# Two-layer trunk of parallel attention, state-space mixing and squared-ReLU MLP

A Trainium2 kernel in Tile, and a series of changes to it. Each change is traced through the code, then its result is given.

The kernel plans both layers as numbered steps: `slots` holds the projection matmuls of a step, `steps` its other work, and `need` places the load, high half and low half of each weight block a fixed number of steps ahead of its matmuls, unless `early` is given or `pull` moves it. Weights and activations are split into a high and a low part, and each projection forms three products in a PSUM bank of tag `acc`, `yav` or `tmp`. ScalarE evacuates banks and applies the activation functions, VectorE does the subtractions, taps, masks and gates, GpSimd issues the parameter loads, and the sync queue loads the weights. Tiles of one tag share a fixed number of slots, 31 for `u` and 4 for `y`, which are handed out in code order and come back after the last reader. Data dependencies on the tiles order the engines, so the step numbers decide program order and slot order.

## The inputs

The reference program's inputs, by name, type and shape:

~~~text
x: float32 [1, 256, 1024]
positions: int32 [1, 256]
ln1_g: float32 [2, 1024]
ln1_b: float32 [2, 1024]
w_in: float32 [2, 1024, 11296]
conv_w: float32 [2, 4, 4096]
conv_b: float32 [2, 4096]
dt_bias: float32 [2, 32]
a_log: float32 [2, 32]
d_skip: float32 [2, 32]
ssm_norm_w: float32 [2, 2048]
w_attn_proj: float32 [2, 1024, 1024]
w_ssm_proj: float32 [2, 2048, 1024]
w_out: float32 [2, 1024, 1024]
ln2_g: float32 [2, 1024]
ln2_b: float32 [2, 1024]
w_up: float32 [2, 1024, 4096]
w_down: float32 [2, 4096, 1024]
~~~

## The kernel

This version passes the check below. Parts that the changes do not touch are left out, as marked.

~~~python
import math
from collections import defaultdict
from contextlib import ExitStack
import numpy as np
import concourse.bass as bass
import concourse.tile as tile
from concourse import mybir
from concourse._compat import with_exitstack
F32 = mybir.dt.float32
F32R = mybir.dt.float32r
I32 = mybir.dt.int32
AF = mybir.ActivationFunctionType
OP = mybir.AluOpType
D = 1024
S = 256
DEPTH = 2
ALPHA = float(np.float32((2 * DEPTH) ** 0.25))
EPS = 1e-5
NEG = -1.0e30
KD = D // 128
CHUNK = 512
NP = 32 * 5 + 16 + 16
HALVES = 185
HALF = 1024
KF = 32
SLOTS = 370
LATE = 79
U_BUFS = 31
Y_BUFS = 4
LOAD_AHEAD = 8
LOW_AHEAD = 4
START = -10
WARM = 10
SS0, SS_STRIDE = 72, 6.75
SS_AT = tuple(int(SS0 + SS_STRIDE * (2 * g + 1)) + 6 for g in range(8))
AT_S = (98, 111, 118, 125, 132, 138, 145, 152)
AT_V = (111, 125, 132, 138, 145, 152, 159, 165)
def _bcast_rows(ap, offset, n):
    return bass.AP(tensor=ap.tensor, offset=ap.offset + offset, ap=[[0, 128], [1, n]])
def _two_pi_pieces(n, bits):
    rest = 2.0 * math.pi
    out = []
    for _ in range(n):
        if rest == 0.0:
            break
# ... lines 46 to 49 left out
        rest -= p
    return out
@with_exitstack
def trunk(ctx: ExitStack, tc: tile.TileContext, x, xT, pos, w, pch, hp, lnp, out):
    nc = tc.nc
    PSUM = bass.MemoryType.PSUM
    consts = ctx.enter_context(tc.tile_pool(name="consts", bufs=1))
    sb = ctx.enter_context(tc.tile_pool(name="sb", bufs=1))
    ps = ctx.enter_context(tc.tile_pool(name="ps", bufs=1, space=PSUM))
    dram = ctx.enter_context(tc.tile_pool(name="dram", bufs=1, space=bass.MemoryType.DRAM))
# ... lines 60 to 65 left out
    W = {}
    def at(s, fn, *a, **k):
        steps[int(s)].append(lambda: fn(*a, **k))
    busy = set()
    def res(s):
        s = int(s)
        while s in busy:
            s += 1
        busy.add(s)
        return s
    def u_tile(name, dt=F32, shape=(128, 2, CHUNK)):
        return sb.tile(list(shape), dt, name=name, tag="u", bufs=U_BUFS)
    def new_acc(name):
        return ps.tile([128, CHUNK], F32, name=name, tag="acc", bufs=4)
    def new_yav(name):
        return ps.tile([128, CHUNK], F32, name=name, tag="yav", bufs=2)
    def new_tmp(name):
        return ps.tile([128, CHUNK], F32, name=name, tag="tmp", bufs=2)
    raws = {}
    HALVED = ((0, 0), (0, 1), (0, 2))
    def pieces(key, only=None):
        if key not in HALVED:
            return (slice(0, HALF),)
        both = (slice(0, 512), slice(512, HALF))
        return both if only is None else both[only:only + 1]
    def load_half(key, only=None):
        L, h = key
        if key not in raws:
            raws[key] = u_tile(f"raw{L}_{h}", shape=(128, HALF))
        for c in (slice(0, HALF),) if only is None else pieces(key, only):
            nc.sync.dma_start(out=raws[key][:, c], in_=w[L * HALVES + h, :, c])
    def high_half(key, only=None):
        L, h = key
        if key not in W:
            W[key] = u_tile(f"whi{L}_{h}", F32R, (128, HALF))
        for c in pieces(key, only):
            nc.scalar.copy(out=W[key][:, c], in_=raws[key][:, c])
    def low_half(key):
        L, h = key
        lo = u_tile(f"wlo{L}_{h}", F32R, (128, HALF))
        raw = raws.pop(key)
        for c in pieces(key):
            nc.vector.tensor_tensor(out=lo[:, c], in0=raw[:, c], in1=W[key][:, c].bitcast(F32), op=OP.subtract)
        W[key] = (W[key], lo)
    def need(L, h, s, early=None):
        low = s - LOW_AHEAD if early is None else early
        lows[low].append((L, h))
        highs[low - 2].append((L, h))
        loads[low - 2 - LOAD_AHEAD].append((L, h))
    def mm3(o, xh, xl, wh, wl, first, last):
        nc.tensor.matmul(o, xh, wh, start=first, stop=False)
        nc.tensor.matmul(o, xh, wl, start=False, stop=False)
        nc.tensor.matmul(o, xl, wh, start=False, stop=last)
    def cols(base, L, h0, src, alloc, nk=KD, outer_from=None, quiet=False):
        g = {}
        outer_from = nk if outer_from is None else outer_from
        def slot(pairs):
            if "o" not in g:
                g["o"] = alloc()
            for low in range(2):
                for t, k in pairs:
                    wt, c = W[L, h0 + k // 2][low], (k % 2) * CHUNK
                    xh, xl, kk = src(k)
                    for j, x in enumerate((xh, xl)[:2 - low]):
                        nc.tensor.matmul(g["o"][t], x[:, kk, t * 128:t * 128 + 128], wt[:, c:c + CHUNK],
                                         start=(k == 0 and not low and not j), stop=(k == nk - 1 and low == 1))
        s = base
        for k in range(0, outer_from):
            if k % 2 == 0:
                need(L, h0 + k // 2, s)
            slots[s] = (slot, [(0, k), (1, k)])
            s += 1
        for t in range(2):
            for k in range(outer_from, nk, 2):
                if t == 0:
                    need(L, h0 + k // 2, s, base - 12 + k if quiet else None)
                slots[s] = (slot, [(t, k), (t, k + 1)])
                s += 1
        return g
    def acc_pair(name):
        def f():
            f.tile = [new_acc(name + "a"), new_acc(name + "b")]
            return f.tile
        return f
    def yav_pair(name):
        def f():
            f.tile = [new_yav(name + "a"), new_yav(name + "b")]
            return f.tile
        return f
    def rows(base, L, h0, k0, accs, src, outer=False):
        def one(t, n, k):
            wh, wl = W[L, h0 + k - k0]
            xh, xl, kk = src(k)
            mm3(accs()[n, t], xh[:, kk, t * 128:t * 128 + 128], xl[:, kk, t * 128:t * 128 + 128],
                wh[:, n * CHUNK:n * CHUNK + CHUNK], wl[:, n * CHUNK:n * CHUNK + CHUNK], k == 0, k == KF - 1)
        def slot(todo):
            for a in todo:
                one(*a)
# ... lines 164 to 177 left out
    ident = consts.tile([128, 128], F32, name="ident")
# ... lines 179 to 181 left out
    cmask = consts.tile([128, 384], F32, name="cmask")
    amask = consts.tile([128, 256], F32, name="amask")
    mhalf = consts.tile([128, 8], F32, name="mhalf")
    ones = consts.tile([128, 128], F32R, name="ones")
# ... lines 186 to 199 left out
    x_tok = consts.tile([128, 2, D], F32, name="x_tok")
    def new_x(name):
        both = sb.tile([128, KD, 2, S], F32R, name=name, tag="xhl", bufs=1)
        return both[:, :, 0, :], both[:, :, 1, :], both
    X = {}
    X[0] = new_x("x0")
    xraw = {}
    def load_x(j):
        a, n = ((0, 1), (1, 1), (2, 2), (4, 2), (6, 2))[j]
        t = u_tile(f"xraw{j}", shape=(128, n, S))
        nc.sync.dma_start(out=t, in_=xT[:, a:a + n, :])
        xraw[a] = t
    def split_x(k, n):
        src = xraw[k]
        hi, lo = (X[0][i][:, k:k + n, :] for i in range(2))
        nc.scalar.copy(out=hi, in_=src)
        nc.vector.tensor_tensor(out=lo, in0=src, in1=hi.bitcast(F32), op=OP.subtract)
    def load_x_tok():
        nc.sync.dma_start(out=x_tok, in_=x.rearrange("(t p) d -> p t d", p=128))
    cos2 = consts.tile([128, 2, 16], F32, name="cos2")
    sin2 = consts.tile([128, 2, 16], F32, name="sin2")
    R = {}
    def rope_load():
        R["posi"] = consts.tile([128, 2], I32, name="posi")
        nc.gpsimd.dma_start(out=R["posi"], in_=pos)
        R["invf"] = consts.tile([128, 8], F32, name="invf")
        for j in range(8):
            nc.gpsimd.memset(R["invf"][:, j:j + 1], float(np.float32(500000.0 ** (-2.0 * j / 16.0))))
        for n in ("ang", "nrev"):
            R[n] = consts.tile([128, 2, 8], F32, name=n)
    def rope_angles():
        posf = consts.tile([128, 2], F32, name="posf")
# ... lines 232 to 238 left out
        nc.vector.tensor_scalar(out=nrev, in0=nrev, scalar1=MAGIC, scalar2=None, op0=OP.subtract)
    def rope_reduce(a, b):
        ang, nrev = R["ang"], R["nrev"]
        for p in _two_pi_pieces(8, 6)[a:b]:
            nc.vector.scalar_tensor_tensor(out=ang, in0=nrev, scalar=-p, in1=ang, op0=OP.mult, op1=OP.add)
    def rope_sin():
        ang = R["ang"]
        nc.vector.tensor_scalar(out=ang, in0=ang, scalar1=3.1415925, scalar2=-3.1415925, op0=OP.min, op1=OP.max)
        nc.scalar.activation(sin2[:, :, 8:16], ang, AF.Sin)
    def rope_cos():
        ang, nrev = R["ang"], R["nrev"]
        nc.vector.tensor_scalar(out=sin2[:, :, 0:8], in0=sin2[:, :, 8:16], scalar1=-1.0, scalar2=None, op0=OP.mult)
        nc.vector.scalar_tensor_tensor(out=nrev, in0=ang, scalar=-1.0, in1=ang, op0=OP.mult, op1=OP.min)
        nc.vector.tensor_scalar(out=nrev, in0=nrev, scalar1=math.pi / 2, scalar2=None, op0=OP.add)
        for h in range(2):
            nc.scalar.activation(cos2[:, :, 8 * h:8 * h + 8], nrev, AF.Sin)
    def split_psum(s, hi, lo, src):
        nc.scalar.copy(out=hi, in_=src)
        if s is None:
            nc.vector.tensor_tensor(out=lo, in0=src, in1=hi.bitcast(F32), op=OP.subtract)
            return
        at(s, lambda: nc.vector.tensor_tensor(out=lo, in0=src, in1=hi.bitcast(F32), op=OP.subtract))
    def new_T(name):
        return (u_tile(name + "h", F32R, (128, 4, S)), u_tile(name + "l", F32R, (128, 4, S)))
    def transpose_half(s, dst, src, t, j, name):
        tp = new_tmp(name).rearrange("p (k s) -> p k s", k=4)
        for k in range(4):
            nc.tensor.transpose(tp[:, k, :], src[:, k * 128:k * 128 + 128], ident)
        split_psum(s, dst[0][:, j:j + 4, t * 128:t * 128 + 128], dst[1][:, j:j + 4, t * 128:t * 128 + 128], tp)
    def transpose_pair(src, c, name):
        tp = new_tmp(name).rearrange("p (k s) -> p k s", k=2)
        for k in range(2):
            for t in range(2):
                nc.tensor.transpose(tp[:, k, t * 128:t * 128 + 128],
                                    src[:, t, c + k * 128:c + k * 128 + 128], ident)
        return tp
    def rstd_of(dst, src, n):
        nc.gpsimd.tensor_tensor(out=dst, in0=src, in1=mhalf[:, 0:n], op=OP.pow)
    class Norm:
        def __init__(self, name, mix, gb, xn):
            self.name, self.mix, self.gb, self.xn = name, mix, gb, xn
            self.st, self.mv = {}, {}
        def part(self, t, n, bn=True):
            if n == 0:
                self.st[t] = sb.tile([128, 2, 6], F32, name=f"{self.name}st{t}", tag="st", bufs=3)
                self.mv[t] = sb.tile([128, 5], F32, name=f"{self.name}mv{t}", tag="mv", bufs=3)
# ... lines 285 to 289 left out
        def bn(self, t, n):
            nc.vector.bn_stats(out=self.st[t][:, n, :], in_=x_tok[:, t, n * CHUNK:n * CHUNK + CHUNK])
        def stats(self, t):
            mv = self.mv[t]
            nc.vector.bn_aggr(out=mv[:, 0:2], in_=self.st[t])
            nc.vector.tensor_scalar(out=mv[:, 2:3], in0=mv[:, 1:2], scalar1=EPS, scalar2=None, op0=OP.add)
            rstd_of(mv[:, 3:4], mv[:, 2:3], 1)
# ... lines 297 to 313 left out
        def centre(self, t, n):
            xs = x_tok[:, t, n * CHUNK:n * CHUNK + CHUNK]
            nc.vector.scalar_tensor_tensor(out=xs, in0=xs, scalar=self.mv[t][:, 0:1], in1=self.gb()[n][:, 0, :],
                                           op0=OP.subtract, op1=OP.mult)
        def last(self, t, n, eng):
            xs = x_tok[:, t, n * CHUNK:n * CHUNK + CHUNK]
            nc.vector.scalar_tensor_tensor(out=xs, in0=xs, scalar=self.mv[t][:, 3:4], in1=self.gb()[n][:, 1, :],
                                           op0=OP.mult, op1=OP.add)
            eng.dma_start(out=out[t * 128:t * 128 + 128, n * CHUNK:n * CHUNK + CHUNK], in_=xs)
        def turn(self, t, n):
            transpose_half(None, X[self.xn], x_tok[:, t, n * CHUNK:n * CHUNK + CHUNK], t, 4 * n,
                           f"{self.name}x{t}{n}")
    def load_ln(dst, L, which):
        for n in range(2):
            g = u_tile(f"ln{L}{which}{n}")
            for j in range(2):
                nc.gpsimd.dma_start(out=g[:, j, :], in_=_bcast_rows(
                    lnp, ((L * 2 + which) * 2 + j) * D + n * CHUNK, CHUNK))
            dst.append(g)
    def plan_layer(L):
        B = L * SLOTS
        P = {}
        def load_params():
            P["pc"] = sb.tile([128, NP], F32, name=f"pc{L}", tag="pc", bufs=2)
            nc.gpsimd.dma_start(out=P["pc"], in_=pch[L])
            P["hp"] = sb.tile([128, 2, 32], F32, name=f"hpt{L}", tag="hpt", bufs=2)
            nc.gpsimd.dma_start(out=P["hp"], in_=bass.AP(tensor=hp.tensor, offset=hp.offset + L * 64,
                                                         ap=[[0, 128], [32, 2], [1, 32]]))
        at(B - 40 if L else 1, load_params)
        busy.update(B + v + i for v in AT_S for i in range(2))
        xsrc = lambda k: (X[2 * L][0], X[2 * L][1], k)
        def gemm_ct(o, h, half):
            wh, wl = W[L, h]
            for i in range(4):
                k, c = 4 * half + i, (4 * half + i) * 128
                xh, xl, kk = xsrc(k)
                a, b = wh[:, c:c + 128], wl[:, c:c + 128]
                nc.tensor.matmul(o, a, xh[:, kk, :], start=(k == 0), stop=False)
                nc.tensor.matmul(o, a, xl[:, kk, :], start=False, stop=False)
                nc.tensor.matmul(o, b, xh[:, kk, :], start=False, stop=(k == KD - 1))
        def gemm_ct2(o, h, half, src, k0=None, nh=1):
            wh, wl = W[L, h]
            k0 = 4 * half if k0 is None else k0
            end = k0 + 4 == 8 * nh
            def both():
                for i in range(4):
                    x2, kk = src(k0 + i)
                    nc.tensor.matmul(o, wh[:, (4 * half + i) * 128:(4 * half + i) * 128 + 128],
                                     x2[:, kk].rearrange("p j s -> p (j s)"), start=(k0 + i == 0),
                                     stop=(end and i == 3))
            def left():
                for i in range(4):
                    x2, kk = src(k0 + i)
                    nc.tensor.matmul(o[:, 0:S], wl[:, (4 * half + i) * 128:(4 * half + i) * 128 + 128],
                                     x2[:, kk, 0, :], start=False, stop=False)
            for f in (left, both) if k0 % 8 == 4 else (both, left):
                f()
        def take_right(out, o):
            nc.scalar.copy(out=out, in_=o[:, S:2 * S])
        def add_left(out, o):
            nc.vector.tensor_tensor(out=out, in0=o[:, 0:S], in1=out, op=OP.add)
        def dt_slot(half):
            if half == 0:
                P["dtp"] = new_acc(f"dtp{L}")
            gemm_ct(P["dtp"][:, 0:S], 4, half)
        def dt_evac():
            P["dtc"] = sb.tile([32, S], F32, name=f"dtc{L}", tag="csT", bufs=2)
            nc.scalar.copy(out=P["dtc"], in_=P["dtp"][0:32, 0:S])
        def dt_tok():
            dtp = new_tmp(f"dtt{L}")
            for t in range(2):
                nc.tensor.transpose(dtp[:, t * 32:t * 32 + 32], P["dtc"][:, t * 128:t * 128 + 128],
                                    ident[0:32, 0:32])
            P["dtp"] = dtp
        def dt_softplus():
            hpt, dtp = P["hp"], P["dtp"]
            aneg = sb.tile([128, 32], F32, name=f"aneg{L}", tag="aneg", bufs=1)
            dt = sb.tile([128, 2, 32], F32, name=f"dt{L}", tag="dt", bufs=2)
            dw = sb.tile([128, 4, 64], F32, name=f"dw{L}", tag="dw", bufs=1)
            P["dt"] = dt
            dt2 = dt.rearrange("p t h -> p (t h)")
            nc.vector.tensor_tensor(out=dt, in0=dtp[:, 0:64].rearrange("p (t h) -> p t h", t=2),
                                    in1=hpt[:, 0, :].unsqueeze(1).to_broadcast([128, 2, 32]), op=OP.add)
            nc.vector.scalar_tensor_tensor(out=dw[:, 0, :], in0=dt2, scalar=-1.0, in1=dt2, op0=OP.mult, op1=OP.min)
# ... lines 398 to 411 left out
            adt = sb.tile([128, 2, 32], F32, name=f"adt{L}", tag="adt", bufs=1)
            P["adt"] = adt
            nc.vector.tensor_tensor(out=adt, in0=dt, in1=aneg.unsqueeze(1).to_broadcast([128, 2, 32]), op=OP.mult)
        def dt_sums():
            adt = P["adt"]
            csp = new_tmp(f"csp{L}")
            nc.tensor.matmul(csp[0:32, 0:256], adt[:, 0, :], cmask[:, 0:256], start=True, stop=False)
            nc.tensor.matmul(csp[0:32, 128:256], adt[:, 1, :], cmask[:, 0:128], start=False, stop=True)
            csT = sb.tile([32, S], F32, name=f"csT{L}", tag="csT", bufs=2)
            nc.scalar.copy(out=csT, in_=csp[0:32, 0:256])
            P["csT"] = csT
            P["csd"] = dram.tile([32, S], F32, name=f"csd{L}", tag="csd", bufs=2)
            nc.sync.dma_start(out=P["csd"], in_=csT)
        def dt_turn():
            ctp = new_tmp(f"ctp{L}")
            for t in range(2):
                nc.tensor.transpose(ctp[:, t * 32:t * 32 + 32], P["csT"][:, t * 128:t * 128 + 128],
                                    ident[0:32, 0:32])
            cst = sb.tile([128, 2, 32], F32, name=f"cst{L}", tag="cst", bufs=2)
            nc.vector.tensor_copy(cst.rearrange("p t h -> p (t h)"), ctp[:, 0:64])
            P["cst"] = cst
        need(L, 4, B + 8)
        for half in range(2):
            slots[B + 8 + half] = (dt_slot, half)
        at(B + 10, dt_evac)
        at(B + 12, dt_tok)
        at(B + 12, dt_softplus)
        at(B + 17, dt_sums)
        at(B + 27, dt_turn)
        busy.update(B + i for i in (12, 17, 27))
        XB = B + 10
        cacc, c4s = {}, {}
        def conv_slot(i, half):
            if half == 0:
                cacc[i] = new_acc(f"acc_x{L}_{i}")
            gemm_ct(cacc[i][:, 0:S], 5 + i, half)
        def conv_taps(i, first):
            if i % 4 == 0 and first:
                c4s[i // 4] = u_tile(f"cv{L}_{i // 4}", shape=(128, 4, S))
            pc, c, o = P["pc"], c4s[i // 4][:, i % 4, :], cacc[i][:, 0:S]
            q = i * 5
            if first:
                nc.scalar.activation(c, o, AF.Identity, scale=pc[:, q + 3:q + 4], bias=pc[:, q + 4:q + 5])
                return
            for j in range(3):
                d = 3 - j
                nc.vector.scalar_tensor_tensor(out=c[:, d:S], in0=o[:, 0:S - d], scalar=pc[:, q + j:q + j + 1],
                                               in1=c[:, d:S], op0=OP.mult, op1=OP.add)
        def conv_silu(b):
            nc.scalar.activation(c4s[b], c4s[b], AF.Silu)
        xs_t, cbm = {}, {}
        def xs_turn(b, t):
            if t == 0:
                xs_t[b] = u_tile(f"xs{L}{b}")
            tp = new_tmp(f"xtp{L}{b}{t}")
            for i in range(4):
                nc.tensor.transpose(tp[:, i * 128:i * 128 + 128], c4s[b][:, i, t * 128:t * 128 + 128], ident)
            nc.scalar.copy(out=xs_t[b][:, t, :], in_=tp)
        def cb_make(g):
            c4 = c4s[4 + g // 2]
            bt, ct = c4[:, 2 * (g % 2), :], c4[:, 2 * (g % 2) + 1, :]
            cp = new_tmp(f"cbp{L}{g}")
            nc.tensor.matmul(cp[:, 0:256], bt[:, 0:128], ct, start=True, stop=True)
            nc.tensor.matmul(cp[:, 256:384], bt[:, 128:256], ct[:, 128:256], start=True, stop=True)
            cbm[g] = sb.tile([128, 384], F32, name=f"cb{L}{g}", tag="cb", bufs=8)
            nc.vector.tensor_tensor(out=cbm[g], in0=cp[:, 0:384], in1=cmask, op=OP.mult)
        for i in range(32):
            need(L, 5 + i, XB + 2 * i)
            for half in range(2):
                slots[XB + 2 * i + half] = (conv_slot, i, half)
            at(XB + 2 * i + 2, conv_taps, i, True)
            at(XB + 2 * i + 3, conv_taps, i, False)
        for b in range(8):
            r = XB + 8 * b + 8
            at(r + 2, conv_silu, b)
            for j in range(2):
                if b < 4:
                    at(res(r + 7 + j), xs_turn, b, j)
                else:
                    at(res(r + 5 + j), cb_make, 2 * (b - 4) + j)
        T = {}
        def qk_evac(which, c, f):
            tk = T[which + "s", c] = u_tile(f"{which}s{L}{c}")
            for t in range(2):
                nc.scalar.copy(out=tk[:, t, :], in_=f.tile[t])
        def qk_rope(which, c):
            tk = T[which + "s", c]
            rt = sb.tile([128, 2, 8, 16], F32, name=f"{which}r{L}{c}", tag="rope", bufs=1)
            t4 = tk.rearrange("p t (h d) -> p t h d", h=8)
            for o in range(2):
                nc.vector.tensor_tensor(
                    out=rt[:, :, :, 8 * o:8 * o + 8], in0=t4[:, :, :, 8 - 8 * o:16 - 8 * o],
                    in1=sin2[:, :, 8 * o:8 * o + 8].unsqueeze(2).to_broadcast([128, 2, 8, 8]), op=OP.mult)
            a = t4[:, :, :, 0:16]
            nc.vector.tensor_tensor(out=a, in0=a, in1=cos2.unsqueeze(2).to_broadcast([128, 2, 8, 16]), op=OP.mult)
            nc.vector.tensor_tensor(out=a, in0=a, in1=rt, op=OP.add)
        def qk_turn(which, c, j):
            if j == 0:
                T[which, c] = u_tile(f"{which}T{L}{c}", shape=(128, 4, S))
            tp = transpose_pair(T[which + "s", c], 256 * j, f"{which}tp{L}{c}{j}")
            eng = nc.scalar.copy if j == 0 else nc.vector.tensor_copy
            eng(out=T[which, c][:, 2 * j:2 * j + 2, :], in_=tp)
        def v_evac(c, f):
            T["v", c] = u_tile(f"v{L}{c}")
            for t in range(2):
                nc.scalar.copy(out=T["v", c][:, t, :], in_=f.tile[t])
        for c in range(2):
            for i, which in enumerate("qkv"):
                j = 3 * c + i
                base = B + 74 + 8 * (j - 1) if j else B
                f = acc_pair(f"acc_{which}{L}{c}")
                cols(base, L, 37 + 4 * (j - 1) if j else 0, xsrc, f,
                     outer_from=0 if (j == 0 and L) else None, quiet=True)
                if which == "v":
                    at(base + 8, v_evac, c, f)
                else:
                    late = LATE if (j == 0 and not L) else 0
                    at(base + 9, qk_evac, which, c, f)
                    at(base + 9 + late, qk_rope, which, c)
                    at(res(base + 12 + late), qk_turn, which, c, 0)
                    at(res(base + 13 + late), qk_turn, which, c, 1)
        def ct_bank(base, h0, c0, c1, name):
            g = {}
            def slot(c, half):
                if c == c0 and half == 0:
                    g["o"] = new_acc(f"acc_{name}{L}_{c}")
                gemm_ct(g["o"][:, (c - c0) * S:(c - c0) * S + S], h0 + c, half)
            for c in range(c0, c1):
                need(L, h0 + c, base + 2 * c)
                for half in range(2):
                    slots[base + 2 * c + half] = (slot, c, half)
            return g
        zs, ga, gs = {}, {}, {}
        def act_evac(d, b, banks, func, name):
            d[b] = u_tile(f"{name}{L}{b}", shape=(128, 4, S))
            for j in range(2):
                nc.scalar.activation(d[b][:, 2 * j:2 * j + 2, :].rearrange("p k s -> p (k s)"), banks[j]["o"], func)
        for b in range(4):
            banks = [ct_bank(B + 114, 57, 4 * b + 2 * j, 4 * b + 2 * j + 2, "z") for j in range(2)]
            at(B + 114 + 8 * b + 8, act_evac, zs, b, banks, AF.Silu, "z")
        def gate_evac(d, n, f, name):
            d[n] = u_tile(f"{name}{L}{n}")
            for t in range(2):
                nc.scalar.activation(d[n][:, t, :], f.tile[t], AF.Sigmoid)
        for d, name, base, h0 in ((ga, "ga", B + 146, 73), (gs, "gs", B + 162, 81)):
            for n in range(2):
                f = acc_pair(f"acc_{name}{L}{n}")
                cols(base + 8 * n, L, h0 + 4 * n, xsrc, f)
                at(base + 8 * n + 8, gate_evac, d, n, f, name)
        G = {}
        attT = {}
        def at_scores(p):
            sp = [new_tmp(f"sp{L}_{2 * p + i}") for i in range(2)]
            c, kk = p // 4, p % 4
            for a, b in ((0, 128), (128, 384)):
                for i in range(2):
                    qh, kh = T["q", c][64 * i:64 * i + 64, kk, :], T["k", c][64 * i:64 * i + 64, kk, :]
                    nc.tensor.matmul(sp[i][:, a:b], qh[:, a:a + 128], kh[:, 0:b - a], start=True, stop=True)
            for i in range(2):
                at_mask(2 * p + i, sp[i])
        def at_mask(h, sp):
            e = sb.tile([128, 384], F32, name=f"pe{L}_{h}", tag="e15", bufs=4)
            nm = sb.tile([128, 6], F32, name=f"nm{L}_{h}", tag="nm", bufs=3)
            for t, (a, b) in enumerate(((0, 128), (128, 384))):
                nc.vector.tensor_tensor_reduce(out=e[:, a:b], in0=sp[:, a:b], in1=amask[:, 256 + a - b:256], scale=-0.125,
                                               scalar=3.0e38, op0=OP.add, op1=OP.min, accum_out=nm[:, t:t + 1])
            G["e", h], G["nm", h] = e, nm
        def at_exp(h):
            e, nm = G["e", h], G["nm", h]
            for t, (a, b) in enumerate(((0, 128), (128, 384))):
                nc.scalar.activation(e[:, a:b], e[:, a:b], AF.Exp, scale=-1.0, bias=nm[:, t:t + 1],
                                     accum_out=nm[:, 2 + t:3 + t])
        def at_norm(h):
            e, nm = G["e", h], G.pop(("nm", h))
            nc.vector.reciprocal(out=nm[:, 4:6], in_=nm[:, 2:4])
            for t, (a, b) in enumerate(((0, 128), (128, 384))):
                nc.vector.tensor_scalar(out=e[:, a:b], in0=e[:, a:b], scalar1=nm[:, 4 + t:5 + t], scalar2=None,
                                        op0=OP.mult)
        def at_turn(h):
# ... lines 591 to 594 left out
            pt = sb.tile([128, 384], F32, name=f"pts{L}_{h}", tag="pt", bufs=2)
            nc.scalar.copy(out=pt, in_=tp[:, 0:384])
            G["pt", h] = pt
        def at_av(p):
# ... lines 599 to 602 left out
            for t, (a, b) in enumerate(((0, 256), (256, 384))):
                for i in range(2):
                    h = 2 * p + i
                    hs = slice((h % 8) * 64, (h % 8) * 64 + 64)
                    nc.tensor.matmul(av[64 * i:64 * i + 64, 128 * t:256], T["v", h // 8][:, t, hs],
                                     G["pt", h][:, a:b], start=(t == 0), stop=(t == 1))
            for i in range(2):
                G.pop(("pt", 2 * p + i))
        def at_out(s, g):
            if g % 2 == 0:
                attT[g // 2] = new_T(f"attT{L}{g // 2}")
            r = slice(2 * (g % 2), 2 * (g % 2) + 2)
            split_psum(s, attT[g // 2][0][:, r, :], attT[g // 2][1][:, r, :], G.pop(("av", g)))
        def at_pair(p):
            s = B + AT_S[p]
            at(s, at_scores, p)
            for i in range(2):
                at(s + 1 + i, at_exp, 2 * p + i)
                at(s + 2 + i, at_norm, 2 * p + i)
            v = B + AT_V[p]
            r = v - 5
            for i in range(2):
                r = res(r)
                at(r, at_turn, 2 * p + i)
                r += 1
            assert r < v
            at(v, at_av, p)
            if p % 2 == 1:
                at(v + 1, at_out, v + 1, p // 2)
        E = {}
        yT = {}
        def ss_load(p):
            E["pb", p] = sb.tile([128, 2, S], F32, name=f"pb{L}_{p}", tag="pb", bufs=2)
            nc.sync.dma_start(out=E["pb", p].rearrange("p i s -> p (i s)"),
                              in_=P["csd"][2 * p:2 * p + 2, :].rearrange("h s -> (h s)").partition_broadcast(128))
        def ss_seg(p):
            pb = E.pop(("pb", p))
            e = sb.tile([128, 2, 384], F32, name=f"ev{L}_{p}", tag="e3", bufs=3)
            cst = P["cst"]
            for i in range(2):
                h = 2 * p + i
                for t in range(2):
                    nc.vector.tensor_scalar(out=e[:, i, 256 * t:256 + 128 * t], in0=pb[:, i, 128 * t:256],
                                            scalar1=cst[:, t, h:h + 1], scalar2=0.0,
                                            op0=OP.subtract, op1=OP.min)
            E[p] = e
        def ss_exp(p):
            nc.scalar.activation(E[p], E[p], AF.Exp)
        def ss_mask(p):
            e, dt, cb = E[p], P["dt"], cbm[p // 2]
            for i in range(2):
                h = 2 * p + i
                for t in range(2):
                    r = slice(256 * t, 256 + 128 * t)
                    nc.vector.scalar_tensor_tensor(out=e[:, i, r], in0=e[:, i, r], scalar=dt[:, t, h:h + 1],
                                                   in1=cb[:, r], op0=OP.mult, op1=OP.mult)
        def ss_y(p):
            g = p // 2
            if p % 2 == 0:
                E["yp", g] = new_yav(f"yp{L}{g}").rearrange("p (k s) -> p k s", k=2)
            yp, e, xt = E["yp", g][:, p % 2, :], E.pop(p), xs_t[p // 4]
            for t in range(2):
                for i in range(2):
                    hs = slice((2 * (p % 4) + i) * 64, (2 * (p % 4) + i) * 64 + 64)
                    nc.tensor.matmul(yp[64 * i:64 * i + 64, 128 * t:256], xt[:, t, hs],
                                     e[:, i, 256 * t:256 + 128 * t], start=(t == 0), stop=(t == 1))
        def ss_sum(g):
            y = sb.tile([128, 2, S], F32, name=f"y{L}{g}", tag="y", bufs=Y_BUFS)
            yp = E.pop(("yp", g))
            for k in range(2):
                ct = 2 * g + k
                nc.vector.scalar_tensor_tensor(out=y[:, k, :], in0=c4s[ct // 4][:, ct % 4, :],
                                               scalar=P["pc"][:, 176 + ct:177 + ct], in1=yp[:, k, :],
                                               op0=OP.mult, op1=OP.add)
            E["y", g] = y
        def ss_gate(g):
            y = E["y", g]
            k = 2 * (g % 2)
            nc.vector.tensor_tensor(out=y, in0=y, in1=zs[g // 2][:, k:k + 2, :], op=OP.mult)
        def ss_square(g):
            E["sq", g] = sb.tile([128, 2, S], F32, name=f"sq{L}{g}", tag="sq", bufs=1)
            nc.scalar.activation(E["sq", g], E["y", g], AF.Square)
        def ss_add(g):
            sq = E["sq", g]
            nc.vector.tensor_tensor(out=sq[:, 0, :], in0=sq[:, 0, :], in1=sq[:, 1, :], op=OP.add)
        def ss_sq_high(g):
            E["sh", g] = sb.tile([128, 2, S], F32R, name=f"sh{L}{g}", tag="sh", bufs=1)
            nc.scalar.copy(out=E["sh", g][:, 0, :], in_=E["sq", g][:, 0, :])
        def ss_sq_low(g):
            sh = E["sh", g]
            nc.vector.tensor_tensor(out=sh[:, 1, :], in0=E.pop(("sq", g))[:, 0, :], in1=sh[:, 0, :].bitcast(F32),
                                    op=OP.subtract)
        def ss_mean(g):
# ... lines 696 to 699 left out
            r = sb.tile([128, S], F32, name=f"rs{L}{g}", tag="rs", bufs=1)
            rc = sb.tile([128, 8], F32, name=f"rc{L}{g}", tag="rc", bufs=2)
# ... lines 702 to 705 left out
            E["rs", g], E["rc", g] = r, rc
        def ss_rstd(g):
            nc.vector.transpose(E["rs", g].rearrange("p (b r) -> p b r", b=8),
                                E.pop(("rc", g)).unsqueeze(2).to_broadcast([128, 8, 32]))
        def ss_scale(g):
            y, r = E["y", g], E.pop(("rs", g))
            for k in range(2):
                ct = 2 * g + k
                nc.vector.scalar_tensor_tensor(out=y[:, k, :], in0=y[:, k, :],
                                               scalar=P["pc"][:, 160 + ct:161 + ct], in1=r,
                                               op0=OP.mult, op1=OP.mult)
        def ss_high(g):
            if g % 2 == 0:
                yT[g // 2] = new_T(f"yT{L}{g // 2}")
            k = 2 * (g % 2)
            nc.scalar.copy(out=yT[g // 2][0][:, k:k + 2, :], in_=E["y", g])
        def ss_low(g):
            k = 2 * (g % 2)
            hi, lo = (a[:, k:k + 2, :] for a in yT[g // 2])
            nc.vector.tensor_tensor(out=lo, in0=E.pop(("y", g)), in1=hi.bitcast(F32), op=OP.subtract)
        free = 0
        for g in range(8):
            v = B + SS_AT[g]
            for p in (2 * g, 2 * g + 1):
                s = int(B + SS0 + SS_STRIDE * p)
                at(s - 10, ss_load, p)
                at(s - 1, ss_seg, p)
                at(s + 2, ss_exp, p)
                at(s + 3, ss_mask, p)
                at(v, ss_y, p)
            at(v + 1, ss_sum, g)
            s = free = max(v + 2, B + 114 + 8 * (g // 2) + 10, free + 7)
            for i, step in ((-1, ss_gate), (1, ss_square), (2, ss_add), (3, ss_sq_high), (5, ss_sq_low)):
                at(s + i, step, g)
            s = res(s + 8)
            at(s, ss_mean, g)
            at(s + 2, ss_rstd, g)
            at(s + 2, ss_scale, g)
            at(s + 3, ss_high, g)
            at(s + 5, ss_low, g)
        for p in range(8):
            at_pair(p)
        mT, mb = {}, {}
        gb1, gb2 = [], []
        def ap_gate(n, f):
            for t in range(2):
                a = ga[n][:, t, :]
                nc.vector.tensor_tensor(out=a, in0=f.tile[t], in1=a, op=OP.mult)
        def merge(n, t, f):
            m = gs[n][:, t, :]
            nc.vector.tensor_tensor(out=m, in0=f.tile[t], in1=m, op=OP.mult)
            nc.vector.tensor_tensor(out=m, in0=m, in1=ga[n][:, t, :], op=OP.add)
        def merge_turn(n, t):
            if t == 0:
                mT[n] = new_T(f"mT{L}{n}")
            transpose_half(None, mT[n], gs[n][:, t, :], t, 0, f"mTt{L}{n}{t}")
        for n in range(2):
            f = acc_pair(f"acc_ap{L}{n}")
            cols(B + 178 + 8 * n, L, 89 + 4 * n, lambda k: (*attT[k // 4], k % 4), f)
            at(B + 178 + 8 * n + 8, ap_gate, n, f)
        for n in range(2):
# ... lines 767 to 782 left out
        def new_x_at(i):
            X[i] = new_x(f"x{i}")
# ... lines 785 to 797 left out
        M = B + 242
        hT, hr = {}, {}
        msrc = lambda k: (X[2 * L + 1][0], X[2 * L + 1][1], k)
        def up_relu(c, t, o):
            if t == 0:
                hr[c] = u_tile(f"rl{L}{c}")
            nc.scalar.activation(hr[c][:, t, :], o, AF.Relu)
        def up_square(c, t):
            r = hr[c][:, t, :]
            nc.vector.tensor_tensor(out=r, in0=r, in1=r, op=OP.mult)
        def up_turn(s, t):
            if t == 0:
                hT[0] = new_T(f"hT{L}0")
            transpose_half(s, hT[0], hr[0][:, t, :], t, 0, f"hTt{L}{t}")
# ... lines 812 to 817 left out
        ub = {}
        def up_slot(c, i, half):
            if half == 0:
                ub[c, i] = (new_tmp if i % 2 else new_yav)(f"up{L}{c}{i}")
            gemm_ct2(ub[c, i], 125 + 8 * (c - 1) + i, half, lambda k: (X[2 * L + 1][2], k))
        def up_part(c, i):
            return hr[c][:, i // 2, (i % 2) * S:(i % 2) * S + S]
        def up_right(c, i):
            if i == 0:
                hr[c] = u_tile(f"rl{L}{c}")
            take_right(up_part(c, i), ub[c, i])
        def up_left(c, i):
            add_left(up_part(c, i), ub.pop((c, i)))
        def up_relu_square(c, j):
            r = hr[c][:, j, :]
            nc.vector.scalar_tensor_tensor(out=r, in0=r, scalar=0.0, in1=r, op0=OP.max, op1=OP.mult)
        def up_high(c, j):
            if j == 0:
                hT[c] = new_T(f"hT{L}{c}")
            nc.scalar.copy(out=hT[c][0][:, 2 * j:2 * j + 2, :], in_=hr[c][:, j, :].rearrange("p (k s) -> p k s", k=2))
        def up_low(c, j):
            nc.vector.tensor_tensor(out=hT[c][1][:, 2 * j:2 * j + 2, :],
                                    in0=hr[c][:, j, :].rearrange("p (k s) -> p k s", k=2),
                                    in1=hT[c][0][:, 2 * j:2 * j + 2, :].bitcast(F32), op=OP.subtract)
# ... lines 842 to 856 left out
        def dacc():
            if not D2:
                for n in range(2):
                    for t in range(2):
                        D2[n, t] = new_acc(f"acc_d{L}{n}{t}")
            return D2
# ... lines 863 to 874 left out
        if last:
# ... lines 876 to 883 left out
            for n in range(2):
                at(e + 4, nm2.last, 1, n, (nc.sync, nc.scalar)[n])
            return
        at(e, nm2.scale, 0)
        at(e + 2, nm2.part, 1, 0, False)
        at(e + 3, nm2.turn, 0, 0)
        at(e + 3, nm2.bn, 1, 0)
        at(e + 4, nm2.part, 1, 1)
        at(e + 4, nm2.turn, 0, 1)
        at(e + 4, nm2.stats, 1)
        at(e + 4, nm2.scale, 1)
        at(e + 7, nm2.turn, 1, 0)
        at(e + 8, nm2.turn, 1, 1)
        busy.update(e + i for i in (3, 4, 7, 8))
    at(3, late_consts)
    at(2, rope_load)
    at(74, rope_angles)
    at(76, rope_reduce, 0, 4)
    at(77, rope_reduce, 4, 8)
    at(78, rope_sin)
    at(79, rope_cos)
    at(150, load_x_tok)
    for L in range(DEPTH):
        plan_layer(L)
    def pull(d, first):
        for s in sorted(s for s in d if s < first):
            d[first] += d.pop(s)
        d[first].sort()
    for d, first in ((loads, START + 1), (highs, -3), (lows, -3)):
        pull(d, first)
    first = {id(d): d.pop(s) for d, s in ((loads, START + 1), (highs, -3), (lows, -3))}
    load_x(0)
    load_half((0, 0), 0)
# ... lines 917 to 935 left out
    for s in range(START, DEPTH * SLOTS + 10):
# ... lines 937 to 944 left out
        if s in slots:
            fn, *a = slots[s]
            fn(*a)
def _cols(m, c0, n):
    kb = m.shape[0] // 256
    a = m[:, c0:c0 + n * CHUNK].reshape(kb, 2, 128, n, CHUNK)
    return a.transpose(3, 0, 2, 1, 4).reshape(n * kb, 128, HALF)
def _rows(m):
    return m.reshape(-1, 128, D)
def _tiles(m, starts):
    out = [m[:, a:a + 128].reshape(-1, KD, 128, 128).transpose(0, 2, 1, 3).reshape(-1, 128, HALF) for a in starts]
    return np.concatenate(out)
def _layout(inputs):
    f = {k: np.asarray(v) for k, v in inputs.items()}
    halves, pch, hp, lnp = [], [], [], []
    X = 5120
# ... lines 961 to 999 left out
def kernel(**inputs):
# ... lines 1001 to 1004 left out
    for name, a in _layout(inputs).items():
        a = np.ascontiguousarray(a)
        arrays[f"in_{name}_dram"] = a
        args.append(nc.dram_tensor(f"in_{name}_dram", a.shape, mybir.dt.from_np(a.dtype), kind="ExternalInput").ap())
    args.append(nc.dram_tensor("out_0_dram", (S, D), F32, kind="ExternalOutput").ap())
# ... lines 1010 to 1014 left out
~~~

## The check

Each version is built for the chip and then run in the instruction-level simulator with its race detector on. The run must end, and the outputs must be finite and agree with the reference within bounds. A version can fail by a data race (a PSUM bank conflict among them), a semaphore race, a deadlock, NaN or inf, wrong values, a read of memory that it has not written, or a refusal by the build. The simulator fills memory that was never written with NaN and refuses most reads of bytes that still belong to an earlier tile. Tile gives a tile its slot at its first write; tiles of one tag take their slots in the order in which the code first writes them, while other ready work may be reordered; a deadlock over slots is found when the kernel is built.

## Change 1, to the kernel above

~~~diff
--- before.py
+++ after.py
@@ -88,6 +88,8 @@
             return (slice(0, HALF),)
         both = (slice(0, 512), slice(512, HALF))
         return both if only is None else both[only:only + 1]
+    def aside(h):
+        return 5 <= h < 37 and h % 2
     def load_half(key, only=None):
         L, h = key
         if key not in raws:
@@ -105,7 +107,8 @@
         lo = u_tile(f"wlo{L}_{h}", F32R, (128, HALF))
         raw = raws.pop(key)
         for c in pieces(key):
-            nc.vector.tensor_tensor(out=lo[:, c], in0=raw[:, c], in1=W[key][:, c].bitcast(F32), op=OP.subtract)
+            eng = nc.gpsimd if aside(h) else nc.vector
+            eng.tensor_tensor(out=lo[:, c], in0=raw[:, c], in1=W[key][:, c].bitcast(F32), op=OP.subtract)
         W[key] = (W[key], lo)
     def need(L, h, s, early=None):
         low = s - LOW_AHEAD if early is None else early
@@ -370,8 +373,8 @@
                 f()
         def take_right(out, o):
             nc.scalar.copy(out=out, in_=o[:, S:2 * S])
-        def add_left(out, o):
-            nc.vector.tensor_tensor(out=out, in0=o[:, 0:S], in1=out, op=OP.add)
+        def add_left(out, o, to=None):
+            nc.vector.tensor_tensor(out=out if to is None else to, in0=o[:, 0:S], in1=out, op=OP.add)
         def dt_slot(half):
             if half == 0:
                 P["dtp"] = new_acc(f"dtp{L}")
@@ -444,7 +447,14 @@
         def conv_slot(i, half):
             if half == 0:
                 cacc[i] = new_acc(f"acc_x{L}_{i}")
-            gemm_ct(cacc[i][:, 0:S], 5 + i, half)
+            gemm_ct2(cacc[i], 5 + i, half, lambda k: (X[2 * L][2], k))
+        rights = {}
+        def conv_right(i):
+            if i % 2 == 0:
+                rights[i // 2] = sb.tile([128, 2, S], F32, name=f"xr{L}_{i // 2}", tag="y", bufs=Y_BUFS)
+            take_right(rights[i // 2][:, i % 2, :], cacc[i])
+        def conv_left(i):
+            add_left(rights[i // 2][:, i % 2, :], cacc[i], cacc[i][:, 0:S])
         def conv_taps(i, first):
             if i % 4 == 0 and first:
                 c4s[i // 4] = u_tile(f"cv{L}_{i // 4}", shape=(128, 4, S))
@@ -479,7 +489,9 @@
             need(L, 5 + i, XB + 2 * i)
             for half in range(2):
                 slots[XB + 2 * i + half] = (conv_slot, i, half)
-            at(XB + 2 * i + 2, conv_taps, i, True)
+            at(XB + 2 * i + 2, conv_right, i)
+            at(XB + 2 * i + 2, conv_left, i)
+            at(XB + 2 * i + 3, conv_taps, i, True)
             at(XB + 2 * i + 3, conv_taps, i, False)
         for b in range(8):
             r = XB + 8 * b + 8
~~~

The x-convolution matmuls now go through `gemm_ct2`, with `conv_right` and `conv_left` joining the two bank halves before the taps, and odd `low_half` subtractions move to `nc.gpsimd`. Two things are to be checked: whether `cacc[i][:, 0:S]` holds the sum of all three products when `conv_taps` reads it, and whether the `rights` tiles and the `ss_sum` tiles can share the slots of tag `y` without a circular wait.

`gemm_ct2` gets `cacc[i]`, one bank of 512 fp32 columns, and `X[2 * L][2]`, whose `x2[:, kk]` puts the high part of x in columns 0–255 and the low part in 256–511. `both` adds `wh` times each part over eight k; `left` adds `wl` times the high part to `o[:, 0:S]`. Only k = 0 carries `start`; it is the first matmul and covers all 512 columns. `conv_right` copies columns 256–511 to SBUF, and `conv_left` writes the sum into columns 0–255. Both stand at `XB + 2 * i + 2`, `conv_taps` one step later, and the data dependency makes it read all three products.

Tile `rights[j]` is first written at B + 12 + 4j and last read by `conv_left(2j + 1)` at B + 14 + 4j; the next starts at B + 16 + 4j. One of four slots is in use. The sixteenth ends at B + 74, and `ss_sum(0)` comes at B + 85. Layer 0's last group is planned from s = 181, layer 1's first `rights` tile at 382. No circle forms. The moved subtractions keep their place in the step order and touch only `u` tiles in SBUF, which GpSimd can reach.

Verdict: it passes the check.

Result: the version passed the check.

## Change 2, on top of change 1

~~~diff
--- before.py
+++ after.py
@@ -107,8 +107,7 @@
         lo = u_tile(f"wlo{L}_{h}", F32R, (128, HALF))
         raw = raws.pop(key)
         for c in pieces(key):
-            eng = nc.gpsimd if aside(h) else nc.vector
-            eng.tensor_tensor(out=lo[:, c], in0=raw[:, c], in1=W[key][:, c].bitcast(F32), op=OP.subtract)
+            nc.vector.tensor_tensor(out=lo[:, c], in0=raw[:, c], in1=W[key][:, c].bitcast(F32), op=OP.subtract)
         W[key] = (W[key], lo)
     def need(L, h, s, early=None):
         low = s - LOW_AHEAD if early is None else early
@@ -437,16 +436,16 @@
         for half in range(2):
             slots[B + 8 + half] = (dt_slot, half)
         at(B + 10, dt_evac)
-        at(B + 12, dt_tok)
-        at(B + 12, dt_softplus)
-        at(B + 17, dt_sums)
-        at(B + 27, dt_turn)
-        busy.update(B + i for i in (12, 17, 27))
+        at(B + 13, dt_tok)
+        at(B + 13, dt_softplus)
+        at(B + 21, dt_sums)
+        at(B + 36, dt_turn)
+        busy.update(B + i for i in (13, 21, 36))
         XB = B + 10
         cacc, c4s = {}, {}
         def conv_slot(i, half):
             if half == 0:
-                cacc[i] = new_acc(f"acc_x{L}_{i}")
+                cacc[i] = (new_yav if i % 3 == 2 else new_acc)(f"acc_x{L}_{i}")
             gemm_ct2(cacc[i], 5 + i, half, lambda k: (X[2 * L][2], k))
         rights = {}
         def conv_right(i):
@@ -491,16 +490,16 @@
                 slots[XB + 2 * i + half] = (conv_slot, i, half)
             at(XB + 2 * i + 2, conv_right, i)
             at(XB + 2 * i + 2, conv_left, i)
-            at(XB + 2 * i + 3, conv_taps, i, True)
-            at(XB + 2 * i + 3, conv_taps, i, False)
+            at(XB + 2 * i + 4, conv_taps, i, True)
+            at(XB + 2 * i + 5, conv_taps, i, False)
         for b in range(8):
             r = XB + 8 * b + 8
-            at(r + 2, conv_silu, b)
+            at(r + 5, conv_silu, b)
             for j in range(2):
                 if b < 4:
-                    at(res(r + 7 + j), xs_turn, b, j)
+                    at(res(r + 12 + j), xs_turn, b, j)
                 else:
-                    at(res(r + 5 + j), cb_make, 2 * (b - 4) + j)
+                    at(res(r + 12 + j), cb_make, 2 * (b - 4) + j)
         T = {}
         def qk_evac(which, c, f):
             tk = T[which + "s", c] = u_tile(f"{which}s{L}{c}")
@@ -636,7 +635,7 @@
             for i in range(2):
                 r = res(r)
                 at(r, at_turn, 2 * p + i)
-                r += 1
+                r += 1 + p // 7
             assert r < v
             at(v, at_av, p)
             if p % 2 == 1:
@@ -749,7 +748,7 @@
             s = free = max(v + 2, B + 114 + 8 * (g // 2) + 10, free + 7)
             for i, step in ((-1, ss_gate), (1, ss_square), (2, ss_add), (3, ss_sq_high), (5, ss_sq_low)):
                 at(s + i, step, g)
-            s = res(s + 8)
+            s = res(s + 9)
             at(s, ss_mean, g)
             at(s + 2, ss_rstd, g)
             at(s + 2, ss_scale, g)
@@ -909,11 +908,11 @@
         busy.update(e + i for i in (3, 4, 7, 8))
     at(3, late_consts)
     at(2, rope_load)
-    at(74, rope_angles)
-    at(76, rope_reduce, 0, 4)
-    at(77, rope_reduce, 4, 8)
-    at(78, rope_sin)
-    at(79, rope_cos)
+    at(7, rope_angles)
+    at(8, rope_reduce, 0, 4)
+    at(9, rope_reduce, 4, 8)
+    at(10, rope_sin)
+    at(11, rope_cos)
     at(150, load_x_tok)
     for L in range(DEPTH):
         plan_layer(L)
~~~

Every third convolution accumulator moves to tag `yav`, the `low_half` subtractions return to `nc.vector`, and the dt, tap, silu, transpose, norm and rope steps are rescheduled. Two things are to be checked: whether each `yav` bank taken by `conv_slot` is released before the next first write of its slot needs it, and whether every moved step still follows its producers and precedes its readers.

`yav` has two slots. A bank with `i % 3 == 2` is first written at XB + 2i and last read by `conv_taps(i, False)` at `XB + 2 * i + 5`; the next such bank, i + 3, starts at XB + 2i + 6. One is live at a time, and the last, i = 29, ends at B + 73, before `ss_y` at B + 84. Three successive i leave two banks in `acc`, which has four slots.

Counted from B, `dt_tok` at 13 follows `dt_evac` at 10; `dt_sums` at 21 precedes `ss_load(0)` at 62, and `dt_turn` at 36 precedes `ss_seg(0)` at 71. Block b has its last taps at XB + 8b + 11, `conv_silu` at XB + 8b + 13, `xs_turn` or `cb_make` from XB + 8b + 20. `cb_make(0)` at 62 precedes `ss_mask(0)` at 75. Rope fills 7 to 11, between `rope_load` at 2 and `qk_rope` at 83. For g = 0, `res(133)` gives 134, so `ss_low(0)` falls on 139, appended before `ss_sum(4)`. For p = 7, r ends at 164, below 165.

Verdict: it passes the check.

Result: the version passed the check.

## Change 3, to the kernel above

~~~diff
--- before.py
+++ after.py
@@ -467,6 +467,10 @@
             for i in range(4):
                 nc.tensor.transpose(tp[:, i * 128:i * 128 + 128], c4s[b][:, i, t * 128:t * 128 + 128], ident)
             nc.scalar.copy(out=xs_t[b][:, t, :], in_=tp)
+        def xs_dt(b, t):
+            x = xs_t[b][:, t, :].rearrange("p (h d) -> p h d", h=8)
+            nc.gpsimd.tensor_tensor(out=x, in0=x, in1=P["dt"][:, t, 8 * b:8 * b + 8].unsqueeze(2).to_broadcast(
+                [128, 8, 64]), op=OP.mult)
         def cb_make(g):
             c4 = c4s[4 + g // 2]
             bt, ct = c4[:, 2 * (g % 2), :], c4[:, 2 * (g % 2) + 1, :]
@@ -486,7 +490,9 @@
             at(r + 2, conv_silu, b)
             for j in range(2):
                 if b < 4:
-                    at(res(r + 7 + j), xs_turn, b, j)
+                    e = res(r + 7 + j)
+                    at(e, xs_turn, b, j)
+                    at(e, xs_dt, b, j)
                 else:
                     at(res(r + 5 + j), cb_make, 2 * (b - 4) + j)
         T = {}
@@ -530,25 +536,29 @@
                     at(base + 9 + late, qk_rope, which, c)
                     at(res(base + 12 + late), qk_turn, which, c, 0)
                     at(res(base + 13 + late), qk_turn, which, c, 1)
-        def ct_bank(base, h0, c0, c1, name):
-            g = {}
-            def slot(c, half):
-                if c == c0 and half == 0:
-                    g["o"] = new_acc(f"acc_{name}{L}_{c}")
-                gemm_ct(g["o"][:, (c - c0) * S:(c - c0) * S + S], h0 + c, half)
-            for c in range(c0, c1):
-                need(L, h0 + c, base + 2 * c)
-                for half in range(2):
-                    slots[base + 2 * c + half] = (slot, c, half)
-            return g
         zs, ga, gs = {}, {}, {}
-        def act_evac(d, b, banks, func, name):
-            d[b] = u_tile(f"{name}{L}{b}", shape=(128, 4, S))
-            for j in range(2):
-                nc.scalar.activation(d[b][:, 2 * j:2 * j + 2, :].rearrange("p k s -> p (k s)"), banks[j]["o"], func)
-        for b in range(4):
-            banks = [ct_bank(B + 114, 57, 4 * b + 2 * j, 4 * b + 2 * j + 2, "z") for j in range(2)]
-            at(B + 114 + 8 * b + 8, act_evac, zs, b, banks, AF.Silu, "z")
+        zb = {}
+        def z_slot(i, half):
+            if half == 0:
+                zb[i] = new_acc(f"acc_z{L}_{i}")
+            gemm_ct2(zb[i], 57 + i, half, lambda k: (X[2 * L][2], k))
+        def z_right(i):
+            if i % 4 == 0:
+                zs[i // 4] = u_tile(f"z{L}{i // 4}", shape=(128, 4, S))
+            take_right(zs[i // 4][:, i % 4, :], zb[i])
+        def z_left(i):
+            add_left(zs[i // 4][:, i % 4, :], zb.pop(i))
+        def z_silu(b):
+            nc.scalar.activation(zs[b], zs[b], AF.Silu)
+        for i in range(16):
+            base = B + 114 + 2 * i
+            need(L, 57 + i, base)
+            for half in range(2):
+                slots[base + half] = (z_slot, i, half)
+            at(base + 2, z_right, i)
+            at(base + 3, z_left, i)
+            if i % 4 == 3:
+                at(base + 4, z_silu, i // 4)
         def gate_evac(d, n, f, name):
             d[n] = u_tile(f"{name}{L}{n}")
             for t in range(2):
@@ -624,7 +634,7 @@
             for i in range(2):
                 r = res(r)
                 at(r, at_turn, 2 * p + i)
-                r += 1
+                r += 1 + p // 7
             assert r < v
             at(v, at_av, p)
             if p % 2 == 1:
@@ -649,13 +659,9 @@
         def ss_exp(p):
             nc.scalar.activation(E[p], E[p], AF.Exp)
         def ss_mask(p):
-            e, dt, cb = E[p], P["dt"], cbm[p // 2]
-            for i in range(2):
-                h = 2 * p + i
-                for t in range(2):
-                    r = slice(256 * t, 256 + 128 * t)
-                    nc.vector.scalar_tensor_tensor(out=e[:, i, r], in0=e[:, i, r], scalar=dt[:, t, h:h + 1],
-                                                   in1=cb[:, r], op0=OP.mult, op1=OP.mult)
+            e = E[p]
+            nc.vector.tensor_tensor(out=e, in0=e, in1=cbm[p // 2].unsqueeze(1).to_broadcast([128, 2, 384]),
+                                    op=OP.mult)
         def ss_y(p):
             g = p // 2
             if p % 2 == 0:
@@ -734,10 +740,10 @@
                 at(s + 3, ss_mask, p)
                 at(v, ss_y, p)
             at(v + 1, ss_sum, g)
-            s = free = max(v + 2, B + 114 + 8 * (g // 2) + 10, free + 7)
+            s = free = max(v + 2, B + 114 + 8 * (g // 2) + 12, free + 7)
             for i, step in ((-1, ss_gate), (1, ss_square), (2, ss_add), (3, ss_sq_high), (5, ss_sq_low)):
                 at(s + i, step, g)
-            s = res(s + 8)
+            s = res(s + 9)
             at(s, ss_mean, g)
             at(s + 2, ss_rstd, g)
             at(s + 2, ss_scale, g)
~~~

The z projection moves to `gemm_ct2` with one bank per block, dt is multiplied into `xs_t` by `xs_dt` instead of in `ss_mask`, and later steps shift. Two things are to be checked: whether each `ss_sum` can get its slot of tag `y` given when `ss_low` releases it, and whether `xs_dt` scales every `xs_t` element once, by its own token and head, before `ss_y`.

Tag `y` has `Y_BUFS = 4` slots. In layer 0, `ss_sum(g)` first writes its tile at `SS_AT[g] + 1`: steps 85, 99, 112, 126, and 139 for g = 4. A tile lives until `ss_low(g)` reads it. For g = 0 the new line gives s = max(86, 126, 7) = 126, and `res(s + 9)` returns no step below 135. `ss_low(0)`, five later, is therefore at 140 or beyond, and the `ss_low` of groups 1 to 3 come later still.

At 139 `ss_sum(4)` has its input from `ss_y` at 138 and asks for a fifth slot while groups 0 to 3 hold all four. Only an `ss_low` can return one, and `ss_low(0)` is the first. Both are `nc.vector` instructions, and the kernel runs under `tc.manual_schedule()`, in which each engine issues its instructions in the order in which the code wrote them: `ss_low(0)` stands behind the waiting `ss_sum(4)`. Slot waits for `ss_low(0)`, `ss_low(0)` for the queue, the queue for the slot.

`xs_dt` is right: each (b, t) is scaled once, by steps 49 and 50 for b = 3, with heads 8b to 8b + 7, the ones `ss_y` reads.

Verdict: it deadlocks.

Result: the version deadlocked.

~~~text
DeadlockException: Deadlock detected!
Tile y04_2751 (needed by I-2752, InstTensorScalarPtr from kernel.py::680) is waiting for a slot of tag 'y' of pool 'sb' (bufs=4); all of that tag's slots are held by y00_1735, y01_1951, y02_2170, y03_2444.
Tile sqp01_2822 (needed by I-2823, InstMatmult from kernel.py::705) is waiting for a slot of tag 'tmp' of pool 'ps' (bufs=2); all of that tag's slots are held by pt0_8_2774, pt0_9_2800.
If the tiles on a line above must be live at the same time, raise bufs= for their tag or give some of them another tag.
  line 1016, in kernel: with tile.TileContext(nc) as tc:
~~~

## Change 4, on top of change 2

~~~diff
--- before.py
+++ after.py
@@ -33,6 +33,7 @@
 WARM = 10
 SS0, SS_STRIDE = 72, 6.75
 SS_AT = tuple(int(SS0 + SS_STRIDE * (2 * g + 1)) + 6 for g in range(8))
+GATES = 180
 AT_S = (98, 111, 118, 125, 132, 138, 145, 152)
 AT_V = (111, 125, 132, 138, 145, 152, 159, 165)
 def _bcast_rows(ap, offset, n):
@@ -89,7 +90,7 @@
         both = (slice(0, 512), slice(512, HALF))
         return both if only is None else both[only:only + 1]
     def aside(h):
-        return 5 <= h < 37 and h % 2
+        return (5 <= h < 37 or 57 <= h < 73) and h % 2
     def load_half(key, only=None):
         L, h = key
         if key not in raws:
@@ -107,7 +108,8 @@
         lo = u_tile(f"wlo{L}_{h}", F32R, (128, HALF))
         raw = raws.pop(key)
         for c in pieces(key):
-            nc.vector.tensor_tensor(out=lo[:, c], in0=raw[:, c], in1=W[key][:, c].bitcast(F32), op=OP.subtract)
+            eng = nc.gpsimd if aside(h) else nc.vector
+            eng.tensor_tensor(out=lo[:, c], in0=raw[:, c], in1=W[key][:, c].bitcast(F32), op=OP.subtract)
         W[key] = (W[key], lo)
     def need(L, h, s, early=None):
         low = s - LOW_AHEAD if early is None else early
@@ -476,6 +478,10 @@
             for i in range(4):
                 nc.tensor.transpose(tp[:, i * 128:i * 128 + 128], c4s[b][:, i, t * 128:t * 128 + 128], ident)
             nc.scalar.copy(out=xs_t[b][:, t, :], in_=tp)
+        def xs_dt(b, t):
+            x = xs_t[b][:, t, :].rearrange("p (h d) -> p h d", h=8)
+            nc.gpsimd.tensor_tensor(out=x, in0=x, in1=P["dt"][:, t, 8 * b:8 * b + 8].unsqueeze(2).to_broadcast(
+                [128, 8, 64]), op=OP.mult)
         def cb_make(g):
             c4 = c4s[4 + g // 2]
             bt, ct = c4[:, 2 * (g % 2), :], c4[:, 2 * (g % 2) + 1, :]
@@ -497,7 +503,9 @@
             at(r + 5, conv_silu, b)
             for j in range(2):
                 if b < 4:
-                    at(res(r + 12 + j), xs_turn, b, j)
+                    e = res(r + 12 + j)
+                    at(e, xs_turn, b, j)
+                    at(e, xs_dt, b, j)
                 else:
                     at(res(r + 12 + j), cb_make, 2 * (b - 4) + j)
         T = {}
@@ -541,34 +549,41 @@
                     at(base + 9 + late, qk_rope, which, c)
                     at(res(base + 12 + late), qk_turn, which, c, 0)
                     at(res(base + 13 + late), qk_turn, which, c, 1)
-        def ct_bank(base, h0, c0, c1, name):
-            g = {}
-            def slot(c, half):
-                if c == c0 and half == 0:
-                    g["o"] = new_acc(f"acc_{name}{L}_{c}")
-                gemm_ct(g["o"][:, (c - c0) * S:(c - c0) * S + S], h0 + c, half)
-            for c in range(c0, c1):
-                need(L, h0 + c, base + 2 * c)
-                for half in range(2):
-                    slots[base + 2 * c + half] = (slot, c, half)
-            return g
         zs, ga, gs = {}, {}, {}
-        def act_evac(d, b, banks, func, name):
-            d[b] = u_tile(f"{name}{L}{b}", shape=(128, 4, S))
-            for j in range(2):
-                nc.scalar.activation(d[b][:, 2 * j:2 * j + 2, :].rearrange("p k s -> p (k s)"), banks[j]["o"], func)
-        for b in range(4):
-            banks = [ct_bank(B + 114, 57, 4 * b + 2 * j, 4 * b + 2 * j + 2, "z") for j in range(2)]
-            at(B + 114 + 8 * b + 8, act_evac, zs, b, banks, AF.Silu, "z")
+        zb = {}
+        def z_slot(i, half):
+            if half == 0:
+                zb[i] = new_acc(f"acc_z{L}_{i}")
+            gemm_ct2(zb[i], 57 + i, half, lambda k: (X[2 * L][2], k))
+        def z_right(i):
+            if i % 4 == 0:
+                zs[i // 4] = u_tile(f"z{L}{i // 4}", shape=(128, 4, S))
+            take_right(zs[i // 4][:, i % 4, :], zb[i])
+        def z_left(i):
+            add_left(zs[i // 4][:, i % 4, :], zb.pop(i))
+        def z_silu(b):
+            nc.scalar.activation(zs[b], zs[b], AF.Silu)
+        for i in range(16):
+            base = B + 114 + 2 * i
+            need(L, 57 + i, base)
+            for half in range(2):
+                slots[base + half] = (z_slot, i, half)
+            at(base + 2, z_right, i)
+            at(base + 3, z_left, i)
+            if i % 4 == 3:
+                at(base + 4, z_silu, i // 4)
         def gate_evac(d, n, f, name):
             d[n] = u_tile(f"{name}{L}{n}")
             for t in range(2):
-                nc.scalar.activation(d[n][:, t, :], f.tile[t], AF.Sigmoid)
+                nc.scalar.copy(out=d[n][:, t, :], in_=f.tile[t])
+        def gate_sigmoid(d, n):
+            nc.scalar.activation(d[n], d[n], AF.Sigmoid)
         for d, name, base, h0 in ((ga, "ga", B + 146, 73), (gs, "gs", B + 162, 81)):
             for n in range(2):
                 f = acc_pair(f"acc_{name}{L}{n}")
                 cols(base + 8 * n, L, h0 + 4 * n, xsrc, f)
                 at(base + 8 * n + 8, gate_evac, d, n, f, name)
+                at(B + GATES + n, gate_sigmoid, d, n)
         G = {}
         attT = {}
         def at_scores(p):
@@ -660,13 +675,9 @@
         def ss_exp(p):
             nc.scalar.activation(E[p], E[p], AF.Exp)
         def ss_mask(p):
-            e, dt, cb = E[p], P["dt"], cbm[p // 2]
-            for i in range(2):
-                h = 2 * p + i
-                for t in range(2):
-                    r = slice(256 * t, 256 + 128 * t)
-                    nc.vector.scalar_tensor_tensor(out=e[:, i, r], in0=e[:, i, r], scalar=dt[:, t, h:h + 1],
-                                                   in1=cb[:, r], op0=OP.mult, op1=OP.mult)
+            e = E[p]
+            nc.vector.tensor_tensor(out=e, in0=e, in1=cbm[p // 2].unsqueeze(1).to_broadcast([128, 2, 384]),
+                                    op=OP.mult)
         def ss_y(p):
             g = p // 2
             if p % 2 == 0:
@@ -745,15 +756,15 @@
                 at(s + 3, ss_mask, p)
                 at(v, ss_y, p)
             at(v + 1, ss_sum, g)
-            s = free = max(v + 2, B + 114 + 8 * (g // 2) + 10, free + 7)
+            s = free = max(v + 2, B + 114 + 8 * (g // 2) + 12, free + 7)
             for i, step in ((-1, ss_gate), (1, ss_square), (2, ss_add), (3, ss_sq_high), (5, ss_sq_low)):
                 at(s + i, step, g)
             s = res(s + 9)
             at(s, ss_mean, g)
-            at(s + 2, ss_rstd, g)
-            at(s + 2, ss_scale, g)
-            at(s + 3, ss_high, g)
-            at(s + 5, ss_low, g)
+            at(s + 3, ss_rstd, g)
+            at(s + 3, ss_scale, g)
+            at(s + 4, ss_high, g)
+            at(s + 6, ss_low, g)
         for p in range(8):
             at_pair(p)
         mT, mb = {}, {}
~~~

The z projection moves to `gemm_ct2`, dt moves into `xs_t`, the gate sigmoids wait until `GATES`, odd `low_half` work goes to `nc.gpsimd`, and norm steps shift later. Two things are to be checked: whether each `ss_sum` can get its slot of tag `y` given when `ss_low` releases it, and whether `gate_sigmoid` runs after each `gate_evac` and before `ap_gate` and `merge` read the tile.

`rights` tiles and `ss_sum` tiles share the four slots of tag `y`. In layer 0 the last `rights` tile ends with `conv_left(31)` at 74. `ss_sum(g)` then first writes at steps 85, 99, 112 and 126, which takes all four slots, and `ss_sum(4)` follows at 139. For g = 0, s = max(86, 126, 7) = 126; `res(s + 9)` gives 135 or more, and `ss_low`, now at `s + 6`, stands at 141 or more. Groups 1 to 3 are later.

`ss_sum(4)` is ready after `ss_y` at 138 and waits for a fifth slot. The first to come back is that of group 0, after `ss_low(0)`. That is a `nc.vector` instruction two steps behind the waiting one, and `tc.manual_schedule()` makes VectorE keep the order in which the code wrote them. With four slots held and none free, each waits for the other.

The gates lie beyond this point: `gate_evac` runs at 154, 162, 170 and 178, `gate_sigmoid` at 180 and 181, `ap_gate` at 186 and 194. That order is right, but the build is stuck at 139.

Verdict: it deadlocks.

Result: the version deadlocked.

~~~text
DeadlockException: Deadlock detected!
Tile y04_2575 (needed by I-2576, InstTensorScalarPtr from kernel.py::696) is waiting for a slot of tag 'y' of pool 'sb' (bufs=4); all of that tag's slots are held by y00_1549, y01_1775, y02_1994, y03_2268.
Tile sqp01_2646 (needed by I-2647, InstMatmult from kernel.py::721) is waiting for a slot of tag 'tmp' of pool 'ps' (bufs=2); all of that tag's slots are held by pt0_8_2597, pt0_9_2624.
If the tiles on a line above must be live at the same time, raise bufs= for their tag or give some of them another tag.
  line 1032, in kernel: with tile.TileContext(nc) as tc:
~~~
